# A change to a kernel

A Trainium2 kernel in Tile. Each change is traced through the code before it is run; then its result is given, and at the end why.

## The reference

~~~python
import math
import jax, jax.numpy as jnp
from jax import lax
import numpy as np
D_MODEL = 1024
BATCH = 1
SEQ = 1024
DEPTH = 1
GRID_W = 64
HEAD_DIM = 64
N_Q_HEADS = 8
N_KV_HEADS = 2
GQA_GROUP = N_Q_HEADS // N_KV_HEADS
ATTN_WIDTH = N_Q_HEADS * HEAD_DIM
KV_WIDTH = N_KV_HEADS * HEAD_DIM
Q_BLOCK = 128
AXIAL_DIM = HEAD_DIM // 2
ROPE_THETA = 10000.0
CHUNK = 128
N_GROUPS = 8
GMLP_WIDTH = 512
GROUP_DIM = GMLP_WIDTH // N_GROUPS
N_BRANCHES = 2
EPS = 1e-6
IN_SIZES = (ATTN_WIDTH, KV_WIDTH, KV_WIDTH, ATTN_WIDTH,
            GMLP_WIDTH, GMLP_WIDTH, GMLP_WIDTH, N_BRANCHES * D_MODEL)
IN_WIDTH = sum(IN_SIZES)
IN_SPLITS = tuple(int(s) for s in np.cumsum(IN_SIZES)[:-1])
kernel_name = "hybrid_gqa_axialrope_gmlp_gated_merge"
def rmsnorm(x, gain):
    x32 = x.astype(jnp.float32)
    y = x32 * lax.rsqrt(jnp.mean(x32 * x32, axis=-1, keepdims=True) + EPS)
    return (y * gain.astype(jnp.float32)).astype(x.dtype)
def layernorm(x, gain, bias):
    x32 = x.astype(jnp.float32)
    mu = jnp.mean(x32, axis=-1, keepdims=True)
    var = jnp.mean(jnp.square(x32 - mu), axis=-1, keepdims=True)
    y = (x32 - mu) * lax.rsqrt(var + EPS)
    return (y * gain.astype(jnp.float32) + bias.astype(jnp.float32)).astype(x.dtype)
def rope_half(x, ang):
    n = x.shape[-1] // 2
    x1, x2 = x[..., :n], x[..., n:]
    cos, sin = jnp.cos(ang).astype(x.dtype), jnp.sin(ang).astype(x.dtype)
    return jnp.concatenate([x1 * cos - x2 * sin, x1 * sin + x2 * cos], axis=-1)
def axial_rope(x, row_ang, col_ang):
    return jnp.concatenate([rope_half(x[..., :AXIAL_DIM], row_ang),
                            rope_half(x[..., AXIAL_DIM:], col_ang)], axis=-1)
def block_attention(q, k, v):
    B, S = q.shape[0], q.shape[1]
    n_blk = S // Q_BLOCK
    scale = 1.0 / math.sqrt(HEAD_DIM)
    qb = q.reshape(B, n_blk, Q_BLOCK, N_KV_HEADS, GQA_GROUP, HEAD_DIM).transpose(1, 0, 3, 4, 2, 5)
    kt = k.transpose(0, 2, 1, 3)
    vt = v.transpose(0, 2, 1, 3)
    def one_block(q_blk):
        s = jnp.einsum('bhgqd,bhkd->bhgqk', q_blk, kt).astype(jnp.float32) * scale
        p = jax.nn.softmax(s, axis=-1).astype(vt.dtype)
        return jnp.einsum('bhgqk,bhkd->bhgqd', p, vt)
    o = lax.map(one_block, qb)
    return o.transpose(1, 0, 4, 2, 3, 5).reshape(B, S, ATTN_WIDTH)
def hybrid_layer(x, norm_gain, w_in, q_gain, k_gain, w_proj_attn,
                 ln_v_gain, ln_v_bias, w_spatial, b_spatial, w_proj_gmlp,
                 b_merge, w_out):
    B, S, _ = x.shape
    rows = S // GRID_W
    h = rmsnorm(x, norm_gain)
    z = jnp.einsum('bsd,de->bse', h, w_in)
    q, k, v, gate_a, u_in, v_in, gate_b, g_merge = jnp.split(z, IN_SPLITS, axis=-1)
    row_idx = jnp.repeat(jnp.arange(rows, dtype=jnp.float32), GRID_W)
    col_idx = jnp.tile(jnp.arange(GRID_W, dtype=jnp.float32), rows)
    inv_freq = ROPE_THETA ** (-jnp.arange(0, AXIAL_DIM, 2, dtype=jnp.float32) / AXIAL_DIM)
    row_ang = (row_idx[:, None] * inv_freq)[:, None, :]
    col_ang = (col_idx[:, None] * inv_freq)[:, None, :]
    q = axial_rope(rmsnorm(q.reshape(B, S, N_Q_HEADS, HEAD_DIM), q_gain), row_ang, col_ang)
    k = axial_rope(rmsnorm(k.reshape(B, S, N_KV_HEADS, HEAD_DIM), k_gain), row_ang, col_ang)
    v = v.reshape(B, S, N_KV_HEADS, HEAD_DIM)
    attn = block_attention(q, k, v) * jax.nn.silu(gate_a)
    y_a = jnp.einsum('bse,ed->bsd', attn, w_proj_attn)
    u = jax.nn.gelu(u_in)
    vv = layernorm(jax.nn.gelu(v_in), ln_v_gain, ln_v_bias)
    vv = vv.reshape(B, S // CHUNK, CHUNK, N_GROUPS, GROUP_DIM)
    v_mix = jnp.einsum('gij,bcjgd->bcigd', w_spatial, vv) + b_spatial.T[:, :, None]
    gm = u * v_mix.reshape(B, S, GMLP_WIDTH) * jax.nn.silu(gate_b)
    y_b = jnp.einsum('bse,ed->bsd', gm, w_proj_gmlp)
    g = jax.nn.sigmoid(g_merge.reshape(B, S, N_BRANCHES, D_MODEL) + b_merge)
    y = g[:, :, 0, :] * y_a + g[:, :, 1, :] * y_b
    return x + jnp.einsum('bsd,de->bse', y, w_out)
def setup_inputs(seed: int = 0) -> dict:
    key = jax.random.key(seed)
    ks = jax.random.split(key, 16)
    L = DEPTH
    nrm = lambda k, shape, fan: jax.random.normal(k, shape, jnp.float32) * (fan ** -0.5)
    return {
        "x": jax.random.normal(ks[0], (BATCH, SEQ, D_MODEL), jnp.float32),
        "norm_gain": 1.0 + 0.05 * jax.random.normal(ks[1], (L, D_MODEL), jnp.float32),
        "w_in": nrm(ks[2], (L, D_MODEL, IN_WIDTH), D_MODEL),
        "q_gain": 1.0 + 0.05 * jax.random.normal(ks[3], (L, HEAD_DIM), jnp.float32),
        "k_gain": 1.0 + 0.05 * jax.random.normal(ks[4], (L, HEAD_DIM), jnp.float32),
        "w_proj_attn": nrm(ks[5], (L, ATTN_WIDTH, D_MODEL), ATTN_WIDTH),
        "ln_v_gain": 1.0 + 0.05 * jax.random.normal(ks[6], (L, GMLP_WIDTH), jnp.float32),
        "ln_v_bias": 0.02 * jax.random.normal(ks[7], (L, GMLP_WIDTH), jnp.float32),
        "w_spatial": nrm(ks[8], (L, N_GROUPS, CHUNK, CHUNK), CHUNK),
        "b_spatial": 1.0 + 0.05 * jax.random.normal(ks[9], (L, N_GROUPS, CHUNK), jnp.float32),
        "w_proj_gmlp": nrm(ks[10], (L, GMLP_WIDTH, D_MODEL), GMLP_WIDTH),
        "b_merge": 0.02 * jax.random.normal(ks[11], (L, N_BRANCHES, D_MODEL), jnp.float32),
        "w_out": nrm(ks[12], (L, D_MODEL, D_MODEL), D_MODEL),
        "final_gain": 1.0 + 0.05 * jax.random.normal(ks[13], (D_MODEL,), jnp.float32),
    }
def reference(x, norm_gain, w_in, q_gain, k_gain, w_proj_attn, ln_v_gain, ln_v_bias,
              w_spatial, b_spatial, w_proj_gmlp, b_merge, w_out, final_gain):
    for l in range(DEPTH):
        x = hybrid_layer(x, norm_gain[l], w_in[l], q_gain[l], k_gain[l], w_proj_attn[l],
                         ln_v_gain[l], ln_v_bias[l], w_spatial[l], b_spatial[l],
                         w_proj_gmlp[l], b_merge[l], w_out[l])
    return rmsnorm(x, final_gain)
_drawn_inputs = setup_inputs
def setup_inputs(seed=0):
    import zlib
    import numpy as np
    out = dict(_drawn_inputs(seed))
    spreads = {}
    factors = {'q_gain': 8.0,
     'k_gain': 8.0,
     'w_proj_attn': 3.203,
     'ln_v_gain': 5.473,
     'ln_v_bias': 29.435,
     'b_spatial': 5.721,
     'b_merge': 8.0}
    for name, (base, spread) in spreads.items():
        noise = np.random.default_rng([zlib.crc32(name.encode()), seed]).standard_normal(out[name].shape)
        drawn = base * np.exp(spread * noise) if base else spread * noise
        out[name] = __import__('jax').numpy.asarray(drawn.astype(out[name].dtype))
    for name, factor in factors.items():
        out[name] = (out[name] * factor).astype(out[name].dtype)
    return out
~~~

## The kernel

This version passes the check below.

~~~python
import math
from contextlib import ExitStack
import concourse.bass as bass
import concourse.tile as tile
from concourse import mybir
from concourse.masks import make_identity
from concourse._compat import with_exitstack
F32 = mybir.dt.float32
F32R = mybir.dt.float32r
F16 = mybir.dt.float16
AF = mybir.ActivationFunctionType
ALU = mybir.AluOpType
AX = mybir.AxisListType
P = 128
NT = 8
D = 1024
EPS = 1e-6
PSCALE = 32768.0
VSCALE = 16384.0
QKMAX = 32768.0
GELU_C = math.sqrt(2.0 / math.pi)
W_VIN, W_Q, W_KV, W_TR, W_PROJ, W_OUT = 0, 4, 8, 10, 38, 46
C_GAIN, C_BM, C_LNG, C_LNB, C_BSP, C_QG, C_QGS, C_KG, C_KGS, C_COS, C_SIN, C_END = (
    0, 8, 24, 28, 32, 544, 608, 672, 736, 800, 1312, 1824)
@with_exitstack
def hybrid_block_kernel(
    ctx: ExitStack,
    tc: tile.TileContext,
    x: bass.AP,
    xT: bass.AP,
    wall: bass.AP,
    cst: bass.AP,
    fgr: bass.AP,
    wsp: bass.AP,
    out: bass.AP,
):
    nc = tc.nc
    act, dve, pool, pe = nc.scalar, nc.vector, nc.gpsimd, nc.tensor
    sb = ctx.enter_context(tc.tile_pool(name="sb", bufs=1))
    ps = ctx.enter_context(tc.tile_pool(name="ps", bufs=1, space=bass.MemoryType.PSUM))
    NWARM = 10
    NWE = (act, act)
    NWL = (dve, dve)
    BUFS = {"xh": 8, "xl": 8, "T16": 4, "vS": 1, "P": 2, "p16": 2, "og": 2, "rB": 1, "gg": 6}
    def t4(tag, name, dt=F32, shape=(P, 1024)):
        return sb.tile(list(shape), dt, tag=tag, bufs=BUFS[tag], name=name)
    def t2(name, dt=F32):
        return sb.tile([P, 512], dt, tag="t2", bufs=4, name=name)
    def t8(tag, bufs, name, dt=F32R):
        return sb.tile([P, 2, 1024], dt, tag=tag, bufs=bufs, name=name)
    def junk(name):
        return ps_o(name)
    def small(name, n=1):
        return sb.tile([P, n], F32, tag=f"sm{n}", bufs=8 if n == 1 else 3, name=name)
    def const(shape, name, dt=F32):
        return sb.tile(shape, dt, tag=name, bufs=1, name=name)
    def ps_s(name):
        return ps.tile([P, 1024], F32, tag="S", bufs=3, name=name)
    def ps_o(name):
        return ps.tile([P, 512], F32, tag="o", bufs=1, name=name)
    def ps_z(name):
        return ps.tile([P, 512], F32, tag="z", bufs=1, name=name)
    def ps_oz(i, name):
        return (ps_z if i % 2 else ps_o)(name)
    def H(h):
        return slice(512 * h, 512 * h + 512)
    def C(c):
        return slice(128 * c, 128 * c + 128)
    def heads(ap):
        return ap.rearrange("p (h d) -> p h d", d=64)
    mhalf = const([P, 16], "mhalf")
    dve.memset(mhalf, -0.5)
    mscale = const([P, 1], "mscale")
    dve.memset(mscale, 2.0 ** -28)
    warm = const([P, 1], "warm")
    act.activation(warm, mhalf[:, 0:1], AF.Exp)
    cs = const([P, C_BSP], "cs")
    gain = cs[:, C_GAIN:C_GAIN + 8]
    ident = t2("ident")[:, 0:P]
    make_identity(nc, ident)
    identr = const([P, P], "identr", F32R)
    dve.tensor_copy(identr, ident)
    kT8 = sb.tile([P, 8, 1024], F16, tag="kT", bufs=1, name="kT8")
    kT, identh = kT8[:, 0:4, :], kT8[:, 4, 0:P]
    dve.tensor_copy(identh, ident)
    ones = t2("ones")[:, 0:P]
    dve.memset(ones, 1.0)
    def hi_part(eng, hi, raw):
        if eng is pool:
            pool.tensor_scalar(out=hi, in0=raw, scalar1=1.0, scalar2=1.0, op0=ALU.mult, op1=ALU.mult)
        elif eng is act:
            act.copy(hi, raw)
        else:
            dve.tensor_copy(hi, raw)
    def split(hi, lo, raw, eng, eng_lo=dve):
        hi_part(eng, hi, raw)
        eng_lo.tensor_tensor(out=lo, in0=raw, in1=hi if hi.dtype == F16 else hi.bitcast(F32), op=ALU.subtract)
    def load_w(i, half, tag="wraw", bufs=4):
        raw = sb.tile([P, 512], F32, tag=tag, bufs=bufs, name=f"wraw{i}{half}")
        nc.sync.dma_start(out=raw, in_=wall[i, :, H(half)])
        return raw
    def stream_w(i, half, eng=pool, eng_lo=dve):
        raw = load_w(i, half)
        hi = sb.tile([P, 512], F32R, tag="wh", bufs=3, name=f"wh{i}{half}")
        lo = sb.tile([P, 512], F32R, tag="wl", bufs=3, name=f"wl{i}{half}")
        split(hi, lo, raw, eng, eng_lo)
        return hi, lo
    def power_rstd(dst, ssq, n, inv):
        dve.tensor_scalar(out=dst, in0=ssq, scalar1=inv, scalar2=EPS, op0=ALU.mult, op1=ALU.add)
        pool.tensor_tensor(out=dst, in0=dst, in1=mhalf[:, 0:n], op=ALU.pow)
    warmp = ps_z("warmp")
    for i in range(NWARM):
        pe.matmul(warmp[:, 0:P], ones, ones, start=True, stop=True)
    xh, xl = [], []
    def first_w(j):
        nc.sync.dma_start(out=wr[:, 256 * j:256 * j + 256], in_=wall[W_KV, :, 256 * j:256 * j + 256])
    def load_x(dt):
        raw = t4("T16", f"xraw{dt}")
        hi = t4("xh", f"xh{dt}", F32R)
        lo = t4("xl", f"xl{dt}", F32R)
        cuts = [slice(0, 256), slice(256, 512), H(1)] if dt == 0 else [H(0), H(1)] if dt < 3 else [slice(0, 1024)]
        for i, r in enumerate(cuts):
            nc.sync.dma_start(out=raw[:, r], in_=xT[C(dt), r])
            if dt == 0 and i == 0:
                nc.scalar.dma_start(out=cs, in_=cst[:, 0:C_BSP])
            if dt == 0 and i != 1:
                first_w(i // 2)
        for r in cuts:
            act.activation(hi[:, r], raw[:, r], AF.Copy, scale=gain[:, dt:dt + 1])
            dve.scalar_tensor_tensor(out=lo[:, r], in0=raw[:, r], scalar=gain[:, dt:dt + 1], in1=hi[:, r].bitcast(F32),
                                     op0=ALU.mult, op1=ALU.subtract)
        xh.append(hi)
        xl.append(lo)
        return raw
    ssx = const([P, NT], "ssx")
    def add_square(tt):
        xn = t4("og", f"xn{tt}")
        nc.sync.dma_start(out=xn, in_=x[C(tt), :])
        act.activation(xn, xn, AF.Square, accum_out=ssx[:, tt:tt + 1])
    def mm3(o, ah, al, bh, bl, start, stop):
        pe.matmul(o, ah, bh, start=start, stop=False)
        pe.matmul(o, ah, bl, start=False, stop=False)
        pe.matmul(o, al, bh, start=False, stop=stop)
    kvs = [ps_s(f"kv{b}") for b in range(2)]
    kvb = [s[:, H(h)] for s in kvs for h in range(2)]
    for i in range(4):
        for j in range(2):
            dt = 2 * i + j
            if dt == 0:
                wh = sb.tile([P, 512], F32R, tag="wh", bufs=3, name="whk0")
                wl = sb.tile([P, 512], F32R, tag="wl", bufs=3, name="wlk0")
                wr = sb.tile([P, 512], F32, tag="wraw", bufs=4, name="wrawk0")
            raw = load_x(dt)
            if i == 0:
                r = slice(256 * j, 256 * j + 256)
                split(wh[:, r], wl[:, r], wr[:, r], act)
            elif j == 0:
                wh, wl = stream_w(W_KV + i // 2, i % 2, act)
            r = slice(256 * j, 256 * j + 256)
            for tt in range(NT):
                o = kvb[tt // 2][:, 256 * (tt % 2):256 * (tt % 2) + 256]
                mm3(o, xh[dt][:, C(tt)], xl[dt][:, C(tt)], wh[:, r], wl[:, r],
                    dt == 0 and tt % 2 == 0, dt == 7 and tt % 2 == 1)
    kn = t4("T16", "kn")
    vn = t4("T16", "vn")
    for b in range(4):
        src = kvb[b].rearrange("p (t e) -> p t e", e=256)
        r = slice(256 * b, 256 * b + 256)
        act.copy(kn[:, r].rearrange("p (t e) -> p t e", e=128), src[:, :, 0:128])
        dve.tensor_copy(vn[:, r].rearrange("p (t e) -> p t e", e=128), src[:, :, 128:256])
    def nat_weights(first, dts, between=None):
        ws = []
        for dt in dts:
            raw = load_w(first + dt // 2, dt % 2)
            if dt % 2 == 0:
                hi = t4("P" if dt < 4 else "p16", f"nh{first}{dt}", F32R)
            if dt % 4 == 0:
                lo = t8("ptr", 2, f"nl{first}{dt}")
            l = lo[:, dt % 4 // 2, H(dt % 2)]
            split(hi[:, H(dt % 2)], l, raw, NWE[dt % 2], NWL[dt % 2])
            ws.append((hi[:, H(dt % 2)], l))
            if between is not None:
                between(dt)
        return ws
    def nat_group(name, g, ws):
        sp = ps_s(f"{name}{g}")
        for dt in range(8):
            for k in range(2):
                c = C(2 * g + k)
                mm3(sp[:, H(k)], xh[dt][:, c], xl[dt][:, c], ws[dt][0], ws[dt][1], dt == 0, dt == 7)
        return sp
    wv = nat_weights(W_VIN, range(8), add_square)
    ssp = ps_z("ssx")
    gsq = small("gsq")
    gs = const([P, NT], "gs")
    act.activation(gs, gain, AF.Square, accum_out=gsq)
    pe.matmul(ssp[:, 16:17], ones, gsq, start=True, stop=True)
    gsc = const([P, 6], "gsc")
    dve.tensor_scalar(out=gsc[:, 0:1], in0=ssp[:, 16:17], scalar1=2.0 ** -16, scalar2=1e-30, op0=ALU.mult, op1=ALU.add)
    pool.tensor_tensor(out=gsc[:, 0:1], in0=gsc[:, 0:1], in1=mhalf[:, 0:1], op=ALU.pow)
    dve.reciprocal(gsc[:, 1:2], gsc[:, 0:1])
    dve.tensor_scalar(out=gs, in0=gain, scalar1=gsc[:, 0:1], scalar2=None, op0=ALU.mult)
    rstd = const([P, NT], "rstd")
    power_rstd(rstd, ssx, NT, 1.0 / D)
    bmh = const([P, 16], "bmh")
    dve.tensor_scalar(out=bmh, in0=cs[:, C_BM:C_BM + 16], scalar1=0.5, scalar2=None, op0=ALU.mult)
    rstdh = const([P, NT], "rstdh")
    dve.tensor_scalar(out=rstdh, in0=rstd, scalar1=0.5, scalar2=None, op0=ALU.mult)
    rsq = const([P, NT], "rsq")
    dve.tensor_tensor(out=rsq, in0=rstd, in1=rstd, op=ALU.mult)
    wsh = t4("og", "wsh", F32R)
    wsl = t4("og", "wsl", F32R)
    wsr = []
    for h in range(2):
        raw = sb.tile([P, 512], F32, tag="wraw", bufs=4, name=f"wspr{h}")
        wsr.append(raw)
        nc.sync.dma_start(out=raw, in_=wsp[:, H(h)])
        split(wsh[:, H(h)], wsl[:, H(h)], raw, act)
    bsp = t2("bsp")
    nc.sync.dma_start(out=bsp, in_=cst[:, C_BSP:C_BSP + 512])
    bterm = sb.tile([P, 4, 128], F32, tag="wraw", bufs=4, name="bterm")
    for h in range(2):
        pt = ps_o(f"wsum{h}")
        pe.matmul(pt, ones, wsr[h], start=True, stop=True)
        for t in (2 * h, 2 * h + 1):
            for g2 in range(2):
                rows = slice(64 * g2, 64 * g2 + 64)
                dve.scalar_tensor_tensor(
                    out=bterm[rows, t, :], in0=pt[rows, C(2 * (t % 2) + g2)], scalar=cs[rows, C_LNB + t:C_LNB + t + 1],
                    in1=bsp[rows, C(t)], op0=ALU.mult, op1=ALU.add)
    def gelu_of_half(w, t):
        act.activation(t, w, AF.Square, scale=2.0)
        dve.scalar_tensor_tensor(out=t, in0=t, scalar=1.0 / 0.044715, in1=w, op0=ALU.add, op1=ALU.mult)
        act.activation(t, t, AF.Tanh, scale=2.0 * GELU_C * 0.044715)
        dve.scalar_tensor_tensor(out=t, in0=t, scalar=1.0, in1=w, op0=ALU.add, op1=ALU.mult)
    def v_post(c, w):
        g = t2(f"vg{c}")
        gelu_of_half(w, g)
        st = small(f"st{c}", 6)
        dve.bn_stats(st, g)
        mv = small(f"mv{c}", 2)
        dve.bn_aggr(mv, st)
        rs = small(f"rs{c}")
        power_rstd(rs, mv[:, 1:2], 1, 1.0)
        dve.tensor_scalar(out=g, in0=g, scalar1=mv[:, 0:1], scalar2=rs, op0=ALU.subtract, op1=ALU.mult)
        vh = sb.tile([P, 512], F32R, tag="wh", bufs=3, name=f"vh{c}")
        vl = sb.tile([P, 512], F32R, tag="wl", bufs=3, name=f"vl{c}")
        split(vh, vl, g, act)
        return vh, vl
    def spatial(c, vhl):
        vh, vl = vhl
        pt = ps_s(f"sp{c}")
        for t in range(4):
            r = slice(256 * t, 256 * t + 256)
            mm3(pt[:, r], vh[:, C(t)], vl[:, C(t)], wsh[:, r], wsl[:, r], True, True)
        p3 = pt.rearrange("p (k i) -> p k i", k=4)
        for g2 in range(2):
            rows = slice(64 * g2, 64 * g2 + 64)
            act.copy(vm[rows, :, C(c)], p3[rows, :, C(g2)])
    def head_norm(src, tmp, t0, n, name):
        act.activation(tmp, src, AF.Square)
        f = small(name, 16)
        f3 = f.rearrange("p (t h) -> p t h", t=n)
        bc = [P, n, 16 // n]
        dve.tensor_reduce(out=f, in_=heads(tmp), axis=AX.X, op=ALU.add)
        dve.tensor_tensor(out=f3, in0=f3, in1=rsq[:, t0:t0 + n, None].broadcast_to(bc), op=ALU.mult)
        power_rstd(f, f, 16, 1.0 / 64)
        dve.tensor_tensor(out=f3, in0=f3, in1=rstd[:, t0:t0 + n, None].broadcast_to(bc), op=ALU.mult)
        dve.tensor_tensor(out=heads(src), in0=heads(src), in1=f[:, :, None].broadcast_to([P, 16, 64]), op=ALU.mult)
    def rope(src, tmp, A, B, n, nh):
        for k in range(n if nh > 2 else nh):
            def pick(ap, shared):
                v = ap.rearrange("p (t h a b c) -> p t h a b c", t=n, h=nh, a=2, b=2)
                return v[:, k] if nh > 2 else v[:, :, k]
            s5, t5 = pick(src, False), pick(tmp, False)
            b5 = B.rearrange("p t (a b c) -> p t a b c", a=2, b=2)
            b5 = b5[:, k:k + 1] if nh > 2 else b5
            for b in range(2):
                dve.tensor_tensor(out=t5[:, :, :, b, :], in0=s5[:, :, :, 1 - b, :],
                                   in1=b5[:, :, :, b, :].broadcast_to([P, 8, 2, 16]), op=ALU.mult)
        s4 = src.rearrange("p (t h d) -> p t h d", t=n, h=nh)
        dve.tensor_tensor(out=s4, in0=s4, in1=A[:, :, None, :].broadcast_to([P, n, nh, 64]), op=ALU.mult)
        dve.tensor_tensor(out=src, in0=src, in1=tmp, op=ALU.add)
    def q_post(g, qst):
        tmp = t4(("rB", "rB", "T16", "T16")[g], f"qtmp{g}")
        head_norm(qst, tmp, 2 * g, 2, f"qf{g}")
        rope(qst, tmp, Aq[:, 2 * g:2 * g + 2], Bq[:, 2 * g:2 * g + 2], 2, 8)
        q4 = qst.rearrange("p (t h d) -> p t h d", h=8, d=64)
        for k in range(2):
            tt = 2 * g + k
            qs = t4("og", f"qs{tt}", F16).rearrange("p (h d) -> p h d", d=128)
            act.copy(qs[:, :, 0:64], q4[:, k])
            dve.tensor_tensor(out=qs[:, :, 64:128], in0=q4[:, k], in1=qs[:, :, 0:64], op=ALU.subtract)
            full = ps.tile([P, 2, 1024], F16, tag="S", bufs=3, name=f"qtp{tt}") if QTP[g] == "s" else None
            for hh in range(2):
                if full is not None:
                    pt = full[:, hh, 0:512]
                else:
                    pt = ps.tile([P, 512], F16, tag=QTP[g][hh], bufs=1, name=f"qtp{tt}{hh}")
                for h in range(4):
                    pe.transpose(pt[:, C(h)], qs[:, 4 * hh + h, :], identh)
                for i in range(2):
                    act.copy(qT[2 * hh + i][:, :, C(tt)],
                             pt[:, 256 * i:256 * i + 256].rearrange("p (h t) -> p h t", t=128))
    QTP = ("oz", "oo", "s", "s")
    vm = sb.tile([P, 4, 1024], F32, tag="vm", bufs=1, name="vm")
    vst = {}
    def v_group(g):
        sp = nat_group("v", g, wv)
        for k in range(2):
            c = 2 * g + k
            if c % 4 == 0:
                vst["t"] = t8("qT", 4, f"vst{c}", F32)
            vst[c] = vst["t"][:, c % 4 // 2, H(c % 2)]
            act.activation(vst[c], sp[:, H(k)], AF.Copy, scale=rstdh[:, c:c + 1])
    def v_finish(g):
        for c in (2 * g, 2 * g + 1):
            spatial(c, v_post(c, vst[c]))
    v_group(0)
    v_group(1)
    v_group(2)
    v_finish(0)
    v_group(3)
    v_finish(1)
    ktmp = t4("T16", "ktmp")
    rtk = t8("qT", 4, "rtk", F32)
    tq = t4("T16", "tabq")
    tabq = [tq[:, H(i)] for i in range(2)]
    nc.sync.dma_start(out=rtk[:, 0, :], in_=cst[:, C_COS:C_END])
    gq = t2("gq")
    nc.sync.dma_start(out=gq[:, 0:256], in_=cst[:, C_QG:C_QG + 256])
    gsz = gsc[:, 2:6]
    for i in range(2):
        dve.tensor_reduce(out=gsz[:, i:i + 1], in_=gq[:, 128 * i:128 * i + 64], axis=AX.X, op=ALU.max,
                          apply_absolute_value=True)
    dve.tensor_scalar(out=gsz[:, 2:3], in0=gsz[:, 0:1], scalar1=gsz[:, 1:2], scalar2=1e-30, op0=ALU.mult, op1=ALU.max)
    pool.tensor_tensor(out=gsz[:, 2:3], in0=gsz[:, 2:3], in1=mhalf[:, 0:1], op=ALU.pow)
    dve.tensor_scalar(out=gsz[:, 3:4], in0=gsz[:, 2:3], scalar1=QKMAX / math.sqrt(32.0), scalar2=1.0,
                      op0=ALU.mult, op1=ALU.min)
    dve.tensor_scalar(out=gsz[:, 2:3], in0=gsz[:, 2:3], scalar1=gsz[:, 3:4], scalar2=1.0 / math.sqrt(8.0),
                      op0=ALU.mult, op1=ALU.mult)
    for i in range(2):
        dve.tensor_scalar(out=gq[:, C(i)], in0=gq[:, C(i)], scalar1=gsz[:, 2:3], scalar2=gsz[:, 1 - i:2 - i],
                          op0=ALU.mult, op1=ALU.mult)
    for tab, o in (((rtk[:, 1, H(0)], rtk[:, 1, H(1)]), 128), (tabq, 0)):
        for half in range(2):
            dve.tensor_tensor(
                out=heads(tab[half]), in0=heads(rtk[:, 0, H(half)]),
                in1=gq[:, None, o + 64 * half:o + 64 * half + 64].broadcast_to([P, 8, 64]),
                op=ALU.mult)
    Aq, Bq = (heads(t) for t in tabq)
    Ak, Bk = (heads(rtk[:, 1, H(i)]) for i in range(2))
    vS = sb.tile([P, 8, 2, 128], F16, tag="vS", bufs=1, name="vS")
    v3 = vn.rearrange("p (t e) -> p t e", e=128)
    dve.tensor_tensor(out=v3, in0=v3, in1=rstd[:, :, None].broadcast_to([P, 8, 128]), op=ALU.mult)
    vscr = t2("vscr")
    vab, dgv, vinv = (vscr[:, C(i)] for i in range(3))
    e2 = vscr[:, 384:448]
    dve.tensor_reduce(out=vab, in_=vn.rearrange("p (t e) -> p e t", e=128), axis=AX.X, op=ALU.max,
                      apply_absolute_value=True)
    vmx = small("vmx")
    pt = ps_o("vabT")
    pe.transpose(pt[:, 0:P], vab, identr.bitcast(F32))
    dve.tensor_reduce(out=vmx, in_=pt[:, 0:P], axis=AX.X, op=ALU.max)
    dve.tensor_scalar(out=vmx, in0=vmx, scalar1=1e-30, scalar2=None, op0=ALU.max)
    dve.tensor_scalar(out=dgv, in0=identr.bitcast(F32), scalar1=vmx, scalar2=None, op0=ALU.mult)
    pt = ps_z("vmxB")
    pe.matmul(pt[:, 0:P], ones, dgv, start=True, stop=True)
    dve.reciprocal(vinv, pt[:, 0:P])
    dve.tensor_tensor(out=e2, in0=identr[:, 0:64].bitcast(F32), in1=identr[:, 64:128].bitcast(F32), op=ALU.add)
    dve.tensor_tensor(out=vab.rearrange("p (v d) -> p v d", v=2), in0=pt[:, 0:P].rearrange("p (v d) -> p v d", v=2),
                      in1=e2[:, None, :].broadcast_to([P, 2, 64]), op=ALU.mult)
    vsc = const([P, 2], "vsc")
    dve.tensor_reduce(out=vsc, in_=vab.rearrange("p (v d) -> p v d", v=2), axis=AX.X, op=ALU.add)
    dve.tensor_scalar(out=vsc, in0=vsc, scalar1=1.0 / (PSCALE * VSCALE), scalar2=None, op0=ALU.mult)
    dve.tensor_tensor(out=v3, in0=v3, in1=vinv[:, None, :].broadcast_to([P, 8, 128]), op=ALU.mult)
    v4 = vn.rearrange("p (t h d) -> p t h d", h=2, d=64)
    act.activation(vS[:, :, :, 0:64], v4, AF.Copy, scale=VSCALE)
    dve.scalar_tensor_tensor(out=vS[:, :, :, 64:128], in0=v4, scalar=VSCALE, in1=vS[:, :, :, 0:64],
                             op0=ALU.mult, op1=ALU.subtract)
    head_norm(kn, ktmp, 0, 8, "kf")
    rope(kn, ktmp, Ak, Bk, 8, 2)
    k16 = t4("T16", "k16", F16, (P, 2048))
    khl = [k16[:, 0:1024], k16[:, 1024:2048]]
    split(khl[0], khl[1], kn, act)
    for t2k in range(4):
        pt = ps.tile([P, 512], F16, tag="oz"[t2k % 2], bufs=1, name=f"ktp{t2k}")
        for s in range(2):
            for k in range(2):
                pe.transpose(pt[:, C(2 * s + k)], khl[s][:, C(2 * t2k + k)], identh)
        p3 = pt.rearrange("p (s k) -> p s k", s=2)
        for v in range(2):
            for half in range(2):
                dst = kT[64 * half:64 * half + 64, 2 * v:2 * v + 2, 256 * t2k:256 * t2k + 256]
                src = p3[64 * v:64 * v + 64]
                if half == v:
                    dve.tensor_copy(dst, src)
                else:
                    act.copy(dst, src)
    wq = nat_weights(W_Q, range(8))
    qsts = {}
    def q_group(g):
        sp = nat_group("q", g, wq)
        qsts[g] = t4("T16", f"qst{g}")
        act.copy(qsts[g], sp)
    q_group(0)
    v_finish(2)
    q_group(1)
    v_finish(3)
    qT2 = [sb.tile([P, 2, 2, 1024], F16, tag="qT", bufs=4, name=f"qT{i}") for i in range(2)]
    qT = [qT2[j // 2][:, j % 2] for j in range(4)]
    q_post(0, qsts[0])
    q_group(2)
    q_post(1, qsts[1])
    q_group(3)
    rB = t4("rB", "rB")
    for hh in range(2):
        dg = t2(f"dg{hh}")
        for k in range(4):
            tt = 4 * hh + k
            dve.tensor_scalar(out=dg[:, C(k)], in0=identr.bitcast(F32), scalar1=rstdh[:, tt:tt + 1], scalar2=None, op0=ALU.mult)
        if hh == 0:
            rp = ps_s("rb")
        pe.matmul(rp[:, H(hh)], ones, dg, start=True, stop=True)
    act.copy(rB, rp)
    for t in range(4):
        m3 = vm[:, t, :].rearrange("p (c i) -> p c i", i=128)
        dve.scalar_tensor_tensor(out=m3, in0=m3, scalar=cs[:, C_LNG + t:C_LNG + t + 1],
                                 in1=bterm[:, t:t + 1, :].broadcast_to([P, 8, 128]),
                                 op0=ALU.mult, op1=ALU.add)
    def z_mm(o, ws, h, dts=range(8)):
        for dt in dts:
            wh, wl = ws[dt // 4]
            pe.matmul(o, wh[:, C(dt % 4)], xh[dt][:, H(h)], start=(dt == 0), stop=False)
            pe.matmul(o, wh[:, C(dt % 4)], xl[dt][:, H(h)], start=False, stop=False)
            pe.matmul(o, wl[:, C(dt % 4)], xh[dt][:, H(h)], start=False, stop=(dt == 7))
    def silu2(zp, h, name):
        w = t2(f"{name}w")
        dve.tensor_tensor(out=w, in0=zp, in1=rB[:, H(h)], op=ALU.mult)
        t = t2(f"{name}t")
        act.activation(t, w, AF.Tanh)
        dve.scalar_tensor_tensor(out=t, in0=t, scalar=1.0, in1=w, op0=ALU.add, op1=ALU.mult)
        return t
    FB = (ps_z,)
    nfill = []
    def fill_bank(name):
        nfill.append(name)
        return FB[len(nfill) - 1](name) if len(nfill) <= len(FB) else ps_z(name)
    def fill_u(et, h, ws):
        zp = fill_bank(f"u{et}{h}")
        z_mm(zp, ws, h)
        w = t2(f"uw{et}{h}")
        dve.tensor_tensor(out=w, in0=zp, in1=rB[:, H(h)], op=ALU.mult)
        t = t2(f"ut{et}{h}")
        gelu_of_half(w, t)
        pool.tensor_tensor(out=vm[:, et, H(h)], in0=vm[:, et, H(h)], in1=t, op=ALU.mult)
    def fill_b(et, h, ws):
        zp = fill_bank(f"gb{et}{h}")
        z_mm(zp, ws, h)
        t = silu2(zp, h, f"gb{et}{h}")
        pool.tensor_tensor(out=vm[:, et, H(h)], in0=vm[:, et, H(h)], in1=t, op=ALU.mult)
    og, gat = {}, {}
    def fill_a(et, h, ws):
        zp = fill_bank(f"ga{et}{h}")
        z_mm(zp, ws, h)
        t = silu2(zp, h, f"ga{et}{h}")
        if et % 2 == 0 and h == 0:
            w = t8("qT", 4, f"gat{et}", F32)
            for i in range(2):
                gat[et // 2, i] = w[:, :, H(i)]
        dve.scalar_tensor_tensor(out=gat[et // 2, h][:, et % 2, :], in0=t, scalar=vsc[:, et // 2:et // 2 + 1],
                                 in1=og[et][:, H(h)], op0=ALU.mult, op1=ALU.mult)
    T16 = {}
    WENG = (act, pool)
    GSP = (act, act)
    GLO = (dve, dve, dve, dve)
    PTAG = ("T16", "P", "P")
    QTAG = ("T16", "p16", "p16")
    LATE = (1, 5)
    PMIN, QMIN = 12, 12
    def scores(j, qt, h):
        sp = ps_s(f"s{j}{qt}{h}")
        v = j // 2
        qs = qT[j][:, h, C(qt)]
        for hf in range(2):
            pe.matmul(sp[:, H(hf)], qs, kT[:, 2 * v, H(hf)], start=True, stop=False)
            pe.matmul(sp[:, H(hf)], qs, kT[:, 2 * v + 1, H(hf)], start=False, stop=True)
        nm = small(f"nm{j}{qt}{h}")
        dve.tensor_reduce(out=nm, in_=sp, axis=AX.X, op=ALU.max, negate=True)
        n = 16 * j + 2 * qt + h
        Pt = t4(PTAG[n % len(PTAG)] if n >= PMIN else "P", f"P{j}{qt}{h}")
        rsum = small(f"rsum{j}{qt}{h}")
        act.activation(Pt, sp, AF.Exp, bias=nm, accum_out=rsum)
        ri = small(f"ri{j}{qt}{h}")
        act.mul(ri, rsum, 1.0 / PSCALE)
        dve.reciprocal(ri, ri)
        p16 = t4(QTAG[n % len(QTAG)] if n >= QMIN else "p16", f"p16{j}{qt}{h}", F16, (P, 2048))
        hi, lo = p16[:, 0:1024], p16[:, 1024:2048]
        act.activation(hi, Pt, AF.Copy, scale=ri)
        dve.scalar_tensor_tensor(out=lo, in0=Pt, scalar=ri, in1=hi, op0=ALU.mult, op1=ALU.subtract)
        if h == 0:
            T16[j, qt] = sb.tile([P, 2, 16, 128], F16, tag="ptr", bufs=2, name=f"T{j}{qt}")
        nc.sync.dma_start_transpose(T16[j, qt][:, h], p16)
    def mix(j, qt):
        v = j // 2
        ot = ps_o(f"o{j}{qt}")
        T = T16[j, qt]
        for kt in range(8):
            for p in range(2):
                pe.matmul(ot[:, 0:256], vS[:, kt, v, :], T[:, :, 8 * p + kt, :],
                          start=(kt == 0 and p == 0), stop=(kt == 7 and p == 1))
        o2 = sb.tile([64, 256], F32, tag="o2", bufs=1, name=f"o2{j}{qt}")
        act.copy(o2, ot[64:128, 0:256])
        if qt == 0:
            og[j] = t4("og", f"og{j}")
        for h in range(2):
            dve.tensor_tensor(out=og[j][64 * h:64 * h + 64, C(qt)], in0=ot[0:64, C(h)], in1=o2[:, C(h)], op=ALU.add)
    order = ["u2", "a0", "u0", "b1", "u1", "u3", "a1", "b0", "b2", "b3", "a2", "a3"]
    halves = [(o[0], int(o[1]), h) for o in order for h in range(2)]
    ramp = 2
    steps = len(halves) - ramp
    plan = {}
    last = 0
    for i, (k, et, h) in enumerate(halves[ramp:]):
        last = max(last, i * 32 // steps, 8 * et + 4 * h + 3 if k == "a" else 0)
        plan.setdefault(31 if i == steps - 1 else last, []).append((k, et, h))
    hs = [(j, qt, h) for j in range(4) for qt in range(NT) for h in range(2)]
    ws = {}
    base = {"a": 0, "u": 4, "b": 8}
    fill = {"a": fill_a, "u": fill_u, "b": fill_b}
    def run_fill(k, et, h):
        if h == 0:
            ws[k, et] = [stream_w(W_TR + base[k] + et, i, *WENG) for i in range(2)]
        fill[k](et, h, ws[k, et])
    ahead = 5
    for n in range(ahead):
        scores(*hs[n])
    late = {LATE[0]: 2, LATE[1]: 3}
    for i, f in enumerate(halves[:ramp]):
        run_fill(*f)
        if i in late:
            q_post(late[i], qsts[late[i]])
    for n in range(32):
        if ramp + n in late:
            q_post(late[ramp + n], qsts[late[ramp + n]])
        for m in (2 * n + ahead, 2 * n + ahead + 1):
            if m < 64:
                scores(*hs[m])
        mix(*hs[2 * n][:2])
        for f in plan.get(n, []):
            run_fill(*f)
    gmh = sb.tile([P, 4, 1024], F32R, tag="kT", bufs=1, name="gmh")
    gml = []
    for et in range(4):
        gml.append(t4("xl", f"gml{et}", F32R))
        split(gmh[:, et, :], gml[et], vm[:, et, :], GSP[et % 2], GLO[et])
    y_hi = sb.tile([P, 4, 1024], F32, tag="vm", bufs=1, name="y47")
    ys = [t4(("P", "p16")[dt // 2], f"y{dt}") if dt < 4 else y_hi[:, dt - 4, :] for dt in range(8)]
    def proj_b(dt):
        yp = ps_s(f"yb{dt}")
        hi, lo = stream_w(W_PROJ + dt, 1, act, dve)
        for h in range(2):
            for et in range(4):
                mm3(yp[:, H(h)], hi[:, C(et)], lo[:, C(et)], gmh[:, et, H(h)], gml[et][:, H(h)], et == 0, et == 3)
        act.copy(ys[dt], yp)
    def make_forms(q, n, alloc, B, e_sub, e_hi, e_lo):
        count = [0]
        def put(key, raw):
            i = count[0]
            count[0] += 1
            hi, lo = alloc(key, i)
            split(hi, lo, raw, e_hi[i % len(e_hi)], e_lo[i % len(e_lo)])
            for j in range(n):
                B.setdefault(key, []).append((hi[:, j, :], lo[:, j, :]))
        def sub(i, dst, u, v):
            e_sub[i].tensor_tensor(out=dst, in0=u, in1=v, op=ALU.subtract)
        put("11", q[0, 0])
        sub(0, q[0, 0], q[0, 1], q[0, 0])
        put("T1", q[0, 0])
        put("22", q[1, 1])
        sub(1, q[0, 1], q[1, 1], q[0, 1])
        sub(2, q[1, 1], q[1, 1], q[0, 0])
        put("T3", q[0, 1])
        put("T2", q[1, 1])
        put("21", q[1, 0])
        sub(3, q[1, 0], q[1, 0], q[1, 1])
        put("T4", q[1, 0])
    nscale = []
    def unit_scale(ss, n, name):
        nscale.append(name)
        pt = ps_oz(len(nscale), f"us{name}")
        for i in range(n):
            pe.matmul(pt[:, 0:1], mscale.broadcast_to([P, P]), ss[:, i:i + 1], start=(i == 0), stop=(i == n - 1))
        sc = sb.tile([P, 2], F32, tag="sc", bufs=3, name=f"sc{name}")
        act.copy(sc[:, 1:2], pt[:, 0:1])
        pool.tensor_scalar(out=sc[:, 1:2], in0=sc[:, 1:2], scalar1=1.0, scalar2=1e-30, op0=ALU.mult, op1=ALU.add)
        pool.tensor_tensor(out=sc[:, 0:1], in0=sc[:, 1:2], in1=mhalf[:, 0:1], op=ALU.pow)
        pool.tensor_tensor(out=sc[:, 1:2], in0=sc[:, 1:2], in1=sc[:, 0:1], op=ALU.mult)
        pool.tensor_scalar(out=sc[:, 1:2], in0=sc[:, 1:2], scalar1=gsc[:, 1:2], scalar2=1.0, op0=ALU.mult, op1=ALU.mult)
        return sc
    def split16(hi, lo, raw, sc, how):
        if how == "dve":
            act.activation(hi, raw, AF.Copy, scale=sc[:, 0:1])
            dve.scalar_tensor_tensor(out=lo, in0=raw, scalar=sc[:, 0:1], in1=hi, op0=ALU.mult, op1=ALU.subtract)
        else:
            act.activation(raw, raw, AF.Copy, scale=sc[:, 0:1])
            split(hi, lo, raw, pool if how == "pool" else act, pool)
    def seven(name, n, w, B, c, weights):
        def product(key, raw):
            hi, lo = weights(key, raw)
            bank = ps_s(f"{name}{key}")[:, H(0)]
            for j in range(n):
                mm3(bank, hi[:, C(j)], lo[:, C(j)], *B[key][j], j == 0, j == n - 1)
            return bank
        def add(dst, bank, other):
            dve.tensor_tensor(out=dst, in0=bank, in1=other, op=ALU.add)
        a11, a12, a21, a22, s1, s2 = w
        p1 = t2(f"p1{name}")
        act.copy(p1, product("11", a11))
        add(c[0][0], product("21", a12), p1)
        add(c[0][1], product("T2", s2), p1)
        dve.tensor_tensor(out=s2, in0=a12, in1=s2, op=ALU.subtract)
        add(c[1][0], product("T3", a21), c[0][1])
        o = product("T1", s1)
        add(c[1][1], o, c[1][0])
        add(c[0][1], o, c[0][1])
        add(c[0][1], product("22", s2), c[0][1])
        yield
        add(c[1][0], product("T4", a22), c[1][0])
        yield
    def sums(a11, a12, a21, a22, s1, s2):
        dve.tensor_tensor(out=s1, in0=a21, in1=a22, op=ALU.add)
        dve.tensor_tensor(out=s2, in0=s1, in1=a11, op=ALU.subtract)
        dve.tensor_tensor(out=a21, in0=a11, in1=a21, op=ALU.subtract)
        return a11, a12, a21, a22, s1, s2
    GPW = "dve"
    GGTAGS = "xl xl xl rB"
    GAT = ("xh", "xh", "xh", "xh", "kT", "kT", "xl")
    W16B = 4
    WHB = 3
    YB = 2
    XT = ("xh", "xh", "xh", "xh")
    XFTAGS = "ptr og og vS ptr T16 T16 T16 T16 xl xl xl"
    WPL = (dve, dve)
    ASUB = (dve, dve, dve, dve)
    AHI = (act, act)
    ALO = (dve, dve)
    XSUB = (dve, dve, dve, dve)
    XHI = (act, act)
    XLO = (dve, dve)
    XCS = (0, 1, 3, 5)
    EARLY = 2
    MORDER = "w0 g0 w1 g1 w2 A a0 g2 w3 g3 w4 a1 g4 w5 g5 w6 a2 g6 w7 a3 o g7"
    gk = []
    def g_tile(key, i):
        if GAT[i] == "kT":
            if not gk:
                t = sb.tile([P, 4, 2, 512], F32R, tag="kT", bufs=1, name="gk")
                gk.extend(t[:, k] for k in range(4))
            return gk.pop(0), gk.pop(0)
        return [t4(GAT[i], f"gf{key}{p}", F32R).rearrange("p (j t) -> p j t", j=2) for p in range(2)]
    XB, xraw, xfn = {}, {}, []
    XFT = XFTAGS.split()
    def load_chunk(j):
        for dt in (j, j + 4):
            xraw[dt] = t4(XT[j], f"xraw{dt}")
            nc.sync.dma_start(out=xraw[dt], in_=xT[C(dt), :])
    def x_chunk(j):
        q = {}
        for r in range(2):
            dt = j + 4 * r
            for h in range(2):
                t = q[r, h] = xraw[dt][:, None, H(h)]
                dve.scalar_tensor_tensor(out=xraw[dt][:, H(h)], in0=xraw[dt][:, H(h)], scalar=gs[:, dt:dt + 1],
                                         in1=rB[:, H(h)], op0=ALU.mult, op1=ALU.mult)
        def xf_tile(key, i):
            if not xfn:
                tag = XFT.pop(0)
                if tag == "ptr":
                    t = sb.tile([P, 4, 2, 1, 512], F16, tag="ptr", bufs=2, name=f"xf{key}{j}")
                else:
                    t = t4(tag, f"xf{key}{j}", F16, (P, 2048)).rearrange("p (n f k t) -> p n f k t", n=2, f=2, k=1)
                xfn.extend(t[:, n] for n in range(t.shape[1]))
            t = xfn.pop(0)
            return t[:, 0], t[:, 1]
        make_forms(q, 1, xf_tile, XB, XSUB, XHI, XLO)
    for j in range(2):
        load_chunk(j)
    for dt in range(8):
        proj_b(dt)
        if dt in XCS:
            j = XCS.index(dt)
            x_chunk(j)
            if j + 2 < 4:
                load_chunk(j + 2)
    def halves_of(t):
        return [t[:, H(0)], t[:, H(1)]]
    def proj_pair(i, b, G, dst):
        r0, r1 = load_w(W_PROJ + 2 * i, b), load_w(W_PROJ + 2 * i + 1, b)
        s12 = t2(f"ps{b}{i}")
        w = sums(r0[:, 0:256], r0[:, 256:512], r1[:, 0:256], r1[:, 256:512], s12[:, 0:256], s12[:, 256:512])
        count = [0]
        def weights(key, raw):
            t = sb.tile([P, 2, 256], F32R, tag="wh", bufs=WHB, name=f"wp{b}{i}{key}")
            split(t[:, 0], t[:, 1], raw, act, WPL[count[0] % len(WPL)])
            count[0] += 1
            return t[:, 0], t[:, 1]
        for _ in seven(f"y{b}{i}", 2, w, G, [halves_of(d) for d in dst], weights):
            pass
    def pair_weights(dt):
        t = t8("qT", 4, f"graw{dt}", F32)
        nc.sync.dma_start(out=t[:, 0, :], in_=wall[W_TR + 20 + dt])
        nc.sync.dma_start(out=t[:, 1, :], in_=wall[W_TR + 12 + dt])
        a21, a22, a11, a12 = (t[:, k, H(h)] for k in range(2) for h in range(2))
        ss = small(f"gss{dt}", 4)
        for i, t in enumerate((a21, a22, a11, a12)):
            act.activation(junk(f"gsq{dt}{i}"), t, AF.Square, accum_out=ss[:, i:i + 1])
        sc = unit_scale(ss, 4, f"g{dt}")
        return sums(a11, a12, a21, a22, t2(f"s1{dt}"), t2(f"s2{dt}")), sc
    def pair(dt, w, sc):
        def weights(key, raw):
            t = sb.tile([P, 2, 512], F16, tag="wl", bufs=3, name=f"wg{dt}{key}")
            split16(t[:, 0], t[:, 1], raw, sc, GPW)
            return t[:, 0], t[:, 1]
        ga, gb = (t4(GGT.pop(0), f"g{k}{dt}") for k in "ab")
        it = seven(f"g{dt}", 4, w, XB, [halves_of(ga), halves_of(gb)], weights)
        next(it)
        act.activation(ga, ga, AF.Tanh, bias=bmh[:, dt:dt + 1], scale=sc[:, 1:2])
        next(it)
        act.activation(gb, gb, AF.Tanh, bias=bmh[:, 8 + dt:9 + dt], scale=sc[:, 1:2])
        return ga, gb
    GGT = GGTAGS.split() * 16
    def merge(dt, ga, gb, ya):
        dve.scalar_tensor_tensor(out=ga, in0=ga, scalar=1.0, in1=ya, op0=ALU.add, op1=ALU.mult)
        dve.scalar_tensor_tensor(out=ys[dt], in0=gb, scalar=1.0, in1=ys[dt], op0=ALU.add, op1=ALU.mult)
        dve.tensor_tensor(out=ys[dt], in0=ys[dt], in1=ga, op=ALU.add)
    gates, GA, pws, yas = {}, {}, {}, {}
    yhl, who = {}, []
    wor, who4 = [], []
    def load_out():
        for dt in range(8):
            raw = t4("xh", f"wor{dt}")
            nc.sync.dma_start(out=raw, in_=wall[W_OUT + dt])
            wor.append(raw)
    def out_weight(dt):
        if dt == 0:
            who4.append(sb.tile([P, 4, 1024], F32R, tag="kT", bufs=1, name="who"))
        if dt < 2:
            hi, lo = who4[0][:, 2 * dt, :], who4[0][:, 2 * dt + 1, :]
        else:
            hi, lo = (t4(t, f"wo{dt}{k}", F32R) for k, t in enumerate(WOT[dt - 2].split()))
        act.copy(hi, wor[dt])
        dve.tensor_tensor(out=lo, in0=wor[dt], in1=hi.bitcast(F32), op=ALU.subtract)
        who.append((hi, lo))
    WOT = ("xl xl", "xh xh", "xh xh", "og og", "xh xh", "xh vS")
    def split_y(dt):
        if dt < 4:
            t = t8("qT", 4, f"yhl{dt}")
            hi, lo = t[:, 0, :], t[:, 1, :]
        elif dt < 6:
            t = t8("ptr", 2, f"yhl{dt}")
            hi, lo = t[:, 0, :], t[:, 1, :]
        else:
            hi, lo = (t4("T16", f"y{k}{dt}", F32R) for k in "hl")
        act.activation(hi, ys[dt], AF.Copy, scale=0.5)
        dve.scalar_tensor_tensor(out=lo, in0=ys[dt], scalar=0.5, in1=hi.bitcast(F32), op0=ALU.mult, op1=ALU.subtract)
        yhl[dt] = hi, lo
    def try_merge(dt):
        if dt in gates and dt in yas:
            merge(dt, *gates.pop(dt), yas.pop(dt))
    for step in MORDER.split():
        i = int(step[1:] or 0)
        if step[0] == "w":
            pws[i] = pair_weights(i)
        elif step == "A":
            make_forms(gat, 2, g_tile, GA, ASUB, AHI, ALO)
        elif step == "o":
            load_out()
            for dt in range(EARLY):
                out_weight(dt)
                split_y(dt)
        elif step[0] == "g":
            gates[i] = pair(i, *pws.pop(i))
            try_merge(i)
        elif step[0] == "a":
            t = t8("qT", 4, f"ya{i}", F32)
            for k in range(2):
                yas[2 * i + k] = t[:, k, :]
            proj_pair(i, 0, GA, [yas[2 * i], yas[2 * i + 1]])
            for k in range(2):
                try_merge(2 * i + k)
    def finish(tt):
        xn = xr[tt]
        rs = small(f"rs{tt}")
        sq = t4("xl", f"sq{tt}")
        act.activation(sq, xn, AF.Square, accum_out=rs)
        dve.tensor_scalar(out=rs, in0=rs, scalar1=1.0 / D, scalar2=EPS, op0=ALU.mult, op1=ALU.add)
        pool.tensor_tensor(out=rs, in0=rs, in1=mhalf[:, 0:1], op=ALU.pow)
        dve.scalar_tensor_tensor(out=xn, in0=xn, scalar=rs, in1=fg, op0=ALU.mult, op1=ALU.mult)
        nc.sync.dma_start(out=out[C(tt), :], in_=xn)
    def finish_last(tt, h, o, ss):
        xn, y = xr[tt], sqy[:, 1, :]
        dve.tensor_tensor(out=xn[:, H(h)], in0=o, in1=xn[:, H(h)], op=ALU.add)
        act.activation(sqy[:, 0, H(h)], xn[:, H(h)], AF.Square, accum_out=ss[:, h:h + 1])
        if h == 0:
            dve.tensor_scalar(out=ss[:, 2:3], in0=ss[:, 0:1], scalar1=1.0 / D, scalar2=EPS, op0=ALU.mult, op1=ALU.add)
        else:
            dve.scalar_tensor_tensor(out=ss[:, 2:3], in0=ss[:, 1:2], scalar=1.0 / D, in1=ss[:, 2:3],
                                     op0=ALU.mult, op1=ALU.add)
        dve.tensor_tensor(out=y[:, H(h)], in0=xn[:, H(h)], in1=fg[:, H(h)], op=ALU.mult)
        if h == 0:
            return
        pool.tensor_tensor(out=ss[:, 3:4], in0=ss[:, 2:3], in1=mhalf[:, 0:1], op=ALU.pow)
        act.activation(y[:, H(0)], y[:, H(0)], AF.Copy, scale=ss[:, 3:4])
        nc.scalar.dma_start(out=out[C(tt), H(0)], in_=y[:, H(0)])
        dve.tensor_scalar(out=y[:, H(1)], in0=y[:, H(1)], scalar1=ss[:, 3:4], scalar2=None, op0=ALU.mult)
        nc.sync.dma_start(out=out[C(tt), H(1)], in_=y[:, H(1)])
    for dt in range(EARLY, 8):
        out_weight(dt)
        split_y(dt)
    xr = [t4(tag, f"xr{i}") for i, tag in enumerate("P P p16 p16 rB".split())]
    xr4 = sb.tile([P, 4, 1024], F32, tag="vm", bufs=1, name="xr4")
    xr += [xr4[:, i, :] for i in range(3)]
    for i in range(8):
        nc.sync.dma_start(out=xr[i], in_=x[C(i), :])
    fg = t4("xl", "fg")
    nc.sync.dma_start(out=fg, in_=fgr)
    sqy = t8("qT", 4, "sqy", F32)
    sums = small("sums", 4)
    def out_mm(sp, tt, dt, h):
        (yh, yl), (ph, pl) = yhl[dt], who[dt]
        mm3(sp, yh[:, C(tt)], yl[:, C(tt)], ph[:, H(h)], pl[:, H(h)], dt == 0, dt == 7)
    FIRST = 3
    sps = [ps_s(f"out{tt}") for tt in range(FIRST)]
    for dt in range(8):
        for tt in range(FIRST):
            for h in range(2):
                out_mm(sps[tt][:, H(h)], tt, dt, h)
    for tt in range(FIRST, 7):
        sps.append(ps_s(f"out{tt}"))
        for h in range(2):
            for dt in range(8):
                out_mm(sps[tt][:, H(h)], tt, dt, h)
    last = [ps_oz(h, f"out7{h}") for h in range(2)]
    for h in range(2):
        for dt in range(8):
            out_mm(last[h], 7, dt, h)
    for tt in range(7):
        dve.tensor_tensor(out=xr[tt], in0=sps[tt], in1=xr[tt], op=ALU.add)
        finish(tt)
    for h in range(2):
        finish_last(7, h, last[h], sums)
def _layout(a):
    import numpy as np
    f = np.float32
    x = a["x"][0]
    w = a["w_in"][0]
    def nat(cols, per):
        m = w[:, cols].reshape(8 // per, per, 128, -1).transpose(0, 2, 1, 3)
        return m.reshape(8 // per, 128, 1024)
    tr = np.concatenate([w[:, 768:1792], w[:, 2304:4864]], axis=1)
    tr = tr.reshape(8, 128, 28, 128).transpose(2, 1, 0, 3).reshape(28, 128, 1024)
    pj = np.stack([a["w_proj_attn"][0], a["w_proj_gmlp"][0]])
    pj = pj.reshape(2, 4, 128, 8, 128).transpose(3, 2, 0, 1, 4).reshape(8, 128, 1024)
    wall = np.concatenate([nat(slice(1792, 2304), 2), nat(slice(0, 512), 2), nat(slice(512, 768), 4),
                           tr, pj, a["w_out"][0].reshape(8, 128, 1024)])
    t = np.arange(1024)
    inv = f(10000.0) ** (-np.arange(0, 32, 2, dtype=f) / f(32))
    ra = (t // 64).astype(f)[:, None] * inv
    ca = (t % 64).astype(f)[:, None] * inv
    cos = np.concatenate([np.cos(ra), np.cos(ra), np.cos(ca), np.cos(ca)], axis=1)
    sin = np.concatenate([-np.sin(ra), np.sin(ra), -np.sin(ca), np.sin(ca)], axis=1)
    cos, sin = (m.astype(f).reshape(8, 128, 64).transpose(1, 0, 2).reshape(128, 512) for m in (cos, sin))
    def swap(g):
        return g.reshape(2, 2, 16)[:, ::-1].reshape(64)
    def rep(v):
        return np.broadcast_to(v, (128,) + v.shape).reshape(128, -1)
    qg, kg = a["q_gain"][0], a["k_gain"][0]
    bs = np.repeat(a["b_spatial"][0].reshape(4, 2, 128), 64, axis=1).transpose(1, 0, 2).reshape(128, 512)
    cst = np.concatenate([
        a["norm_gain"][0].reshape(8, 128).T, a["b_merge"][0].reshape(16, 128).T,
        a["ln_v_gain"][0].reshape(4, 128).T, a["ln_v_bias"][0].reshape(4, 128).T, bs,
        rep(qg), rep(swap(qg)), rep(kg), rep(swap(kg)), cos, sin], axis=1)
    wsp = a["w_spatial"][0].transpose(2, 0, 1).reshape(128, 1024)
    arrays = [x, x.T, wall, cst, rep(a["final_gain"]), wsp]
    return [np.ascontiguousarray(v) for v in arrays]
_NAMES = ["x", "xT", "wall", "cst", "fgr", "wsp"]
def kernel(**inputs):
    import numpy as _np
    import concourse.bacc as _bacc
    import concourse.tile as _tile
    from concourse import mybir as _mybir
    from concourse.bass_utils import run_bass_kernel_spmd as _run
    ins = {k: _np.asarray(v) for k, v in inputs.items()}
    nc = _bacc.Bacc("TRN2", target_bir_lowering=False, num_devices=1, dynamic_dma_scratch_size=1024)
    arrays, args = {}, []
    for name, a in zip(_NAMES, _layout(ins)):
        arrays[f"in_{name}_dram"] = a
        args.append(nc.dram_tensor(f"in_{name}_dram", a.shape, _mybir.dt.from_np(a.dtype), kind="ExternalInput").ap())
    args.append(nc.dram_tensor("out_0_dram", (1024, 1024), _mybir.dt.float32, kind="ExternalOutput").ap())
    with _tile.TileContext(nc, schedule_with_timeline_sim=True) as tc:
        hybrid_block_kernel(tc, *args)
    r = _run(nc, [arrays], core_ids=[0])
    return r.results[0]["out_0_dram"].reshape(1, 1024, 1024)
~~~

## The check

Each version is built for the chip and then run in the instruction-level simulator with its race detector on. The run must end, and the outputs must be finite and agree with the reference within bounds. A version can fail by a data race, a semaphore race, a deadlock, NaN or inf, wrong values, a read of memory that it has not written, or a refusal by the build. The simulator fills memory that was never written with NaN and refuses most reads of bytes that still belong to an earlier tile. Tile gives a tile its slot at its first write; tiles of one tag take their slots in the order in which the code first writes them, while other ready work may be reordered; a deadlock over slots is found when the kernel is built. The race detector takes semaphore waits and drains, with what follows from them, as order. Queue order serves between TensorE's matmuls and transposes, except in the row-tile case below; on another engine it does not order a compute instruction's write after an earlier compute instruction's read, whatever the distance. It also counts as data races, when nothing orders them, two engines on one PSUM bank and 32-partition quadrant, reads included; two matmuls from different row tiles of one tiling mode into one bank and quadrant; and two Pool instructions in which different Q7 cores both read or both write the same 16 partitions, the cores being counted from each operand's start partition. A wait on an engine's compute instruction covers its earlier compute instructions. Most reads of SBUF or PSUM bytes last written under another tensor's name are refused, padding included.

## Change 1, to the kernel above

~~~diff
--- before.py
+++ after.py
@@ -81,7 +81,8 @@
     identr = const([P, P], "identr", F32R)
     dve.tensor_copy(identr, ident)
     kT8 = sb.tile([P, 8, 1024], F16, tag="kT", bufs=1, name="kT8")
-    kT, identh = kT8[:, 0:4, :], kT8[:, 4, 0:P]
+    kT = kT8[:, 0:4, :]
+    identh = const([P, P], "identh", F16)
     dve.tensor_copy(identh, ident)
     ones = t2("ones")[:, 0:P]
     dve.memset(ones, 1.0)
@@ -499,22 +500,27 @@
         act.activation(hi, Pt, AF.Copy, scale=ri)
         dve.scalar_tensor_tensor(out=lo, in0=Pt, scalar=ri, in1=hi, op0=ALU.mult, op1=ALU.subtract)
         if h == 0:
-            T16[j, qt] = sb.tile([P, 2, 16, 128], F16, tag="ptr", bufs=2, name=f"T{j}{qt}")
+            t = qt % 4
+            if t < 2:
+                T16[j, qt] = sb.tile([P, 2, 16, 128], F16, tag="ptr", bufs=2, name=f"T{j}{qt}")
+            else:
+                T16[j, qt] = tst[t - 2]
         nc.sync.dma_start_transpose(T16[j, qt][:, h], p16)
+    tst = [kT8[:, 4:8, :].rearrange("p (h a) (k q) -> p h (a k) q", h=2, q=128),
+           sb.tile([P, 2, 16, 128], F16, tag="qT", bufs=4, name="Tst")]
     def mix(j, qt):
         v = j // 2
         ot = ps_o(f"o{j}{qt}")
-        T = T16[j, qt]
-        for kt in range(8):
-            for p in range(2):
-                pe.matmul(ot[:, 0:256], vS[:, kt, v, :], T[:, :, 8 * p + kt, :],
-                          start=(kt == 0 and p == 0), stop=(kt == 7 and p == 1))
-        o2 = sb.tile([64, 256], F32, tag="o2", bufs=1, name=f"o2{j}{qt}")
-        act.copy(o2, ot[64:128, 0:256])
         if qt == 0:
             og[j] = t4("og", f"og{j}")
-        for h in range(2):
-            dve.tensor_tensor(out=og[j][64 * h:64 * h + 64, C(qt)], in0=ot[0:64, C(h)], in1=o2[:, C(h)], op=ALU.add)
+        parts = [(kt, vl, p) for kt in range(8) for vl, p in ((0, 0), (1, 0), (0, 1))]
+        for k in range(2):
+            T = T16[j, qt + k]
+            for n, (kt, vl, p) in enumerate(parts):
+                for h in range(2):
+                    pe.matmul(ot[64 * h:64 * h + 64, C(k)], vS[:, kt, v, 64 * vl:64 * vl + 64], T[:, h, 8 * p + kt, :],
+                              start=(n == 0), stop=(n == len(parts) - 1))
+        act.copy(og[j][:, 128 * qt:128 * qt + 256], ot[:, 0:256])
     order = ["u2", "a0", "u0", "b1", "u1", "u3", "a1", "b0", "b2", "b3", "a2", "a3"]
     halves = [(o[0], int(o[1]), h) for o in order for h in range(2)]
     ramp = 2
@@ -546,7 +552,8 @@
         for m in (2 * n + ahead, 2 * n + ahead + 1):
             if m < 64:
                 scores(*hs[m])
-        mix(*hs[2 * n][:2])
+        if n % 2:
+            mix(*hs[2 * n - 2][:2])
         for f in plan.get(n, []):
             run_fill(*f)
     gmh = sb.tile([P, 4, 1024], F32R, tag="kT", bufs=1, name="gmh")
~~~

### Trace

1. The diff, hunk by hunk.
- Hunk 1: `identh` moves from row 4 of `kT8` to its own constant, [128,128] F16, 256 B per partition. `kT` stays rows 0 to 3 of `kT8`.
- Hunk 2, in `scores`: `T16[j, qt]` is a fresh "ptr" tile for qt%4 of 0 or 1, and `tst[0]` or `tst[1]` for 2 or 3.
- Hunk 2, `tst`: a view of rows 4 to 7 of `kT8`, and one tile `Tst` in tag "qT" (4 slots).
- Hunk 2, `mix`: it takes two query tiles, uses M=64 matmuls into both partition halves of bank "o", and drops `o2` and the adds for one ACT copy into `og`.
- Hunk 3: `mix` runs only at odd n, for query tiles n-1 and n.

2. Identity. `dve.tensor_copy(identh, ident)` writes all [128,128] elements of the new constant before any `pe.transpose(..., identh)`. Nothing else reads row 4 of `kT8` by its old role. The added 256 B are less than the 1024 B that `o2` (256 F32 columns) gave up, so no space question arises. Closed.

3. Views and operands. `kT8[:, 4:8, :]` is 4 x 1024 F16. With h=2, a=2, k=8 and q=128, the strides are h 2048, a 1024, k 128, q 1. Since 8 x 128 = 1024, (a k) is one uniform dimension of 16 steps. `tst[0][:, h]` is therefore [128,16,128], the same shape as the old destination, and it stays inside the partition's row. `Tst` is 2 x 16 x 128 x 2 = 8192 B, exactly the 2 x 1024 x 4 B of tag "qT". `tst` is bound before `scores` is first called. Legal as far as the lines show.

4. New matmuls. Stationary `vS[:, kt, v, 64*vl:64*vl+64]` is [128,64], moving `T[:, h, 8*p+kt, :]` is [128,128], and the output is `ot[64*h:64*h+64, C(k)]`, on partitions 0-63 or 64-127. Does a start in one half clear the other's accumulation? By the Trainium skill's PSUM page, a first matmul clears the bank only over the quadrants that it writes. The halves are quadrants 0-1 and 2-3, so the interleaved groups are independent.
For k=1 the start clears bits on columns 0-127 too, but not their data, and the k=0 groups have ended by then. K is 128 for both, so only column tiles differ, not row tiles. Closed.

5. Values of the product. `parts` gives, per kt, hi·hi (0,0), lo·hi (1,0) and hi·lo (0,1). Only lo·lo is dropped, which is a second-order residue. Output partition 64h+d, column 128k+q, goes to `og[j][:, 128*qt:128*qt+256]`, matching the old placement at `og[j][64*h:..., C(qt)]`. All 256 columns on 128 partitions are written before `act.copy` reads them. Closed.

6. Do the fills of `a` see finished `og` halves? The plan sets n >= 8*et+4*h+3, which is always odd. At n=3, `mix(*hs[4])` handles (0,2) and so completes tiles 0 to 3 before the fill of that trip. At n=31, `hs[60]` is (3,6). Closed.

7. Tag "qT" slots. First writes run vst0, vst4, rtk, qT0, qT1, then Tst (score index 6, at n=0), gat0 (n=3) and gat2. vst0, vst4 and rtk have all had their last reader by then, so qT0, qT1, Tst and gat0 make four. gat2 is item 18 after the ramp: 18*32//22 = 26. By n=26, scores have reached index 58, while qT0 is last read at index 31, so its slot can be free. No cycle.

8. Tag "ptr", two slots. At n=1 scores 7 and 8 are issued. Index 8 is (0,4,h0), a new tile that needs the slot of T00. T00 is read by `mix(0,0)`, which comes later in the same trip. That mix needs only transposes 0 to 3, already issued, so the DMA of index 8 simply waits for it. A fresh tile keeps the old contents apart. Closed, both for order and for deadlock.

9. The same question for `tst`, which is not a fresh tile per use: is a buffer rewritten before its mix in code order? At trip n the code runs
`for m in (2 * n + ahead, 2 * n + ahead + 1):` with ahead = 5, and only then `mix(*hs[2 * n - 2][:2])`.
- n=1: indices 7, 8; tile 4 goes to "ptr". `mix` covers tiles 0 and 1.
- n=2: indices 9, 10; tile 5, "ptr". No mix.
- n=3: indices 11 and 12. `hs[12]` is (0,6,0); 6%4 = 2, so `T16[0,6] = tst[0]`, and `nc.sync.dma_start_transpose(T16[j, qt][:, h], p16)` writes `tst[0][:, 0]`. Next comes `mix(0,2)`, whose `T = T16[0, 2]` is the same `tst[0]`.
So half h=0 holds tile 6's probabilities when the code reads it as tile 2's.

10. Can dependency tracking restore the older data? `tst[0]` is one view of one tile. The write of index 12 is later in code than the write of index 4 and earlier than the read, so the tracked order is write, write, read. The read waits on the newer DMA. There is no race and no stale-tile refusal: the bytes are written under `kT8`'s name and are ordered. Slot renaming, which saved step 8, does not apply.

11. Further trips. At n=5, index 16 is tile 8, (1,0), a fresh "ptr" tile. At n=7, index 20 is (1,2,0), again `tst[0]`, before `mix(0,6)` reads it. A middle trip, n=15: index 36 is (2,2,0), before `mix(1,6)`. At n=27, index 60 is (3,6,0), before `mix(3,2)`. At n=31 no score remains, so only (3,6) is right. `tst[1]` escapes: tile 7, index 14, is issued at n=4 or later (2*4+6 = 14), after the mix of n=3.

12. Does the extra dependence close a cycle? `mix(0,2)` needs the transpose of index 12. The earlier DMAs in line, 8 to 11, wait for `mix(0,0)` at n=1, which needs only 0 to 3. At n=7, index 20 follows 16 to 19, which wait on `mix(0,4)` at n=5, and that one needs 8 to 11. Every dependence goes backwards. The region `kT8` rows 4 to 7 is disjoint from the `kT` rows that scores read, and `gmh` takes the "kT" slot only after the last mix.

13. Size of the error. For seven of eight uses of `tst[0]`, head h=0 of the pair gets attention rows for other queries, 512 tokens later in the same head pair, or query tile 2 of the next pair. All numbers are finite probabilities. With q and k gains multiplied by 8 the softmax is sharp, so different queries pick different keys. The wrong columns cover query tiles 2 and 6, 256 of the 1024 rows, and pass through `w_proj_attn` (scaled by 3.203) into the output. This is no rounding effect.

14. Weighing. Shapes, banks, slots and flags hold. The one fault is certain on every schedule, because it lies in code order itself: `tst[0][:, 0]` is rewritten one trip position too early at n = 3, 7, 11 and on to 27. The forecast is a run that builds, ends with finite outputs, and disagrees with the reference.

Verdict before the run: it gives wrong values (chance of passing: 4 in 100).

### Result

The version gave wrong values.

~~~text
output 0 (1, 1024, 1024): relative error 2.202e-01 (under 2e-2 is asked for); farthest at (0, 307, 203): -2.040091037750244 for 1.1097997426986694
~~~

## Trying a fix

Steps 9 and 11 found this fault: the relative error 2.202e-01 fits `tst[0][:, 0]` holding a later tile's probabilities at seven of its eight uses. The farthest element's row, 307, lies in query tile 2, rows 256 to 383, one of the two tiles affected.

~~~diff
--- before.py
+++ after.py
@@ -550,9 +550,9 @@
         if ramp + n in late:
             q_post(late[ramp + n], qsts[late[ramp + n]])
+        if n % 2:
+            mix(*hs[2 * n - 2][:2])
         for m in (2 * n + ahead, 2 * n + ahead + 1):
             if m < 64:
                 scores(*hs[m])
-        if n % 2:
-            mix(*hs[2 * n - 2][:2])
         for f in plan.get(n, []):
             run_fill(*f)
~~~

At odd n, `mix` needs indices up to 2n+1, and trips before n have issued up to 2n+4. At n=3, index 12 now follows `mix(0, 2)`, so its DMA waits for that read; n=7 to 27 repeat this, and `tst[1]` was already safe. "ptr" reuse and `og` completion keep backward dependences, with no added space. The remaining risk is a hidden race or a shift in the scheduler's slot choices. Chance of passing: 90 in 100.

The patched version passed the check.

The pass confirms that running `mix` ahead of the trip's scores removes the wrong values in the simulator; the patched version was not run on a chip. The patch cures the fault and keeps the views, the M=64 matmuls and the paired mixes. It gives up the place of both scores ahead of `mix`, although only the even index 2n+6 can rewrite `tst[0][:, 0]` too early. No other printed place needs mending.

## Why change 1 failed

The rule comes from the code: program order defines the data, and Tile's tracking preserves that order, wrong as it is here, so nothing races. The previous kernel was protected by a fresh "ptr" tile for every `T16[j, qt]`: a later score could be issued before an older mix, because its write went to another tile. A chip would compute the same wrong values (not run).

The trace in hindsight. The forecast was right. Step 9 decided it: "So half h=0 holds tile 6's probabilities when the code reads it as tile 2's". Recounted and found to hold: gat2 at 18*32//22 = 26, the seven bad trips 3 to 27, and tile 7's index 14 at n=4, after the mix of n=3. The patched version keeps the views, the M=64 matmuls and the slot use, so its pass settles the doubts of steps 3, 4 and 7 for the simulator only. It moves the mix ahead of the scores that steps 8 and 12 worry about, so those two rest on the failing version's own run, which was built and ended with finite values.

To carry over. When per-use tiles are replaced by a persistent buffer in a software-pipelined loop, list by index the writes issued before each read in code order; a fresh tile kept the old data, a reused view does not.
